# A change to a kernel

A Trainium2 kernel in Tile. Each change is traced through the code before it is run; then its result is given, and at the end why.

## The inputs

From the reference program:

~~~python
D_MODEL = 1024
BATCH = 1
SEQ = 512
DEPTH = 2
N_A_LAYERS = DEPTH // 2
N_B_LAYERS = DEPTH - N_A_LAYERS
EXPAND = 2
D_A = EXPAND * D_MODEL
POOL_WINDOWS = (2, 4, 8, 16)
N_POOL_GROUPS = len(POOL_WINDOWS)
POOL_GW = D_A // N_POOL_GROUPS
ATTN_PAIRS = ((128, 1), (512, 4), (2048, 16))
N_GROUPS = len(ATTN_PAIRS)
N_HEADS = 16
HEAD_DIM = D_MODEL // N_HEADS
D_B = N_HEADS * HEAD_DIM
BLK = 128
DN_ALPHA = (2 * DEPTH) ** 0.25
DN_BETA = (8 * DEPTH) ** -0.25
LN_EPS = 1e-5
NEG_INF = -1e30
DEPTH_2 = 1
MIX_W = 1024
CONV_K = 3
CONV_GROUPS = 8
HEAD_DIM_2 = 64
N_KV = 4
HPG = N_HEADS // N_KV
KV_W = N_KV * HEAD_DIM_2
L_CMP = 32
STRIDE_CMP = 16
CMP_HIDDEN = 128
L_SEL = 64
N_SEL_BLOCKS = 16
WINDOW = 512
Q_BLOCK = 16
CHUNK = 128
GM_GROUPS = 8
GM_GW = MIX_W // GM_GROUPS
N_BRANCH = 3
EPS = 1e-6
NEG = -1e30
A_OFF = 0
A_COLS = 4 * MIX_W
B_OFF = A_OFF + A_COLS
B_COLS = 2 * MIX_W + 6 * KV_W + 3 * N_HEADS
C_OFF = B_OFF + B_COLS
C_COLS = 3 * MIX_W
G_OFF = C_OFF + C_COLS
def setup_inputs(seed=0):
    out = dict(first_inputs(seed))
    for name, value in second_inputs(seed + 1).items():
        if name != "x":
            out[name + "_2"] = value
    for name, value in third_inputs(seed + 2).items():
        if name != "x":
            out[name + "_3"] = value
    return out
def setup_inputs(seed=0):
    import zlib
    import numpy as np
    out = dict(_drawn_inputs(seed))
    spreads = {}
    factors = {'norm2_w_3': 3.184}
    for name, (base, spread) in spreads.items():
        noise = np.random.default_rng([zlib.crc32(name.encode()), seed]).standard_normal(out[name].shape)
        drawn = base * np.exp(spread * noise) if base else spread * noise
        out[name] = __import__('jax').numpy.asarray(drawn.astype(out[name].dtype))
    for name, factor in factors.items():
        out[name] = (out[name] * factor).astype(out[name].dtype)
    return out
~~~

## The kernel

This version passes the check below. Parts that the changes do not touch are left out, as marked.

~~~python
import math
from contextlib import ExitStack
import numpy as np
import concourse.bass as bass
import concourse.tile as tile
from concourse import mybir
F32 = mybir.dt.float32
F32R = mybir.dt.float32r
I32 = mybir.dt.int32
U8 = mybir.dt.uint8
AF = mybir.ActivationFunctionType
ALU = mybir.AluOpType
AX = mybir.AxisListType
PSUM = bass.MemoryType.PSUM
P = 128
S = 512
D = 1024
NT = S // P
KT = D // P
ALPHA = 4.0 ** 0.25
LN_EPS = 1e-5
EPS = 1e-6
NEG = -1e30
POOL_W = (2, 4, 8, 16)
SLOPES_1 = [[2.0 ** (-8.0 * (g * 16 + h + 1) / 48) for h in range(16)] for g in range(3)]
SLOPES_2 = [2.0 ** (-8.0 * (h + 1) / 16) for h in range(16)]
LOG_G_MIN = -math.log(1e-6)
NF = 22
# ... lines 29 to 38 stand in the diff
OFF = 1000000
ATT0 = 120
ATT1 = 0
PVOFF2 = 0
TROFF1 = 0
# ... lines 44 to 50 stand in the diff
class K:
    def __init__(self, ctx, tc, I):
        self.tc, self.nc, self.I = tc, tc.nc, I
        self.tasks, self.cols = [], {}
        self.wlo = self.nc.vector
        ep = ctx.enter_context
        self.const = ep(tc.tile_pool(name="const", bufs=1))
        self.wp = ep(tc.tile_pool(name="wp", bufs=3))
        self.big = ep(tc.tile_pool(name="big", bufs=6))
        self.wk = ep(tc.tile_pool(name="wk", bufs=2))
        self.sm = ep(tc.tile_pool(name="sm", bufs=3))
        self.mmp = ep(tc.tile_pool(name="mmp", bufs=3, space=PSUM))
# ... lines 63 to 65 left out
        self.dr = ep(tc.tile_pool(name="dr", bufs=1, space=bass.MemoryType.DRAM))
    def b16(self, dt=F32, shape=(P, KT, S), name="b"):
        return self.big.tile(list(shape), dt, name=name, tag="b16")
    def f(self, name, shape=(P, S), dt=F32):
        return self.wk.tile(list(shape), dt, name=name, tag="f", bufs=8)
    def qt(self, name, shape=(P, 2, S), dt=F32):
        return self.wk.tile(list(shape), dt, name=name, tag="q", bufs=2)
    def a(self, name, shape=(P, S), dt=F32):
        return self.wk.tile(list(shape), dt, name=name, tag="a", bufs=6)
    def x4(self, name, shape=(P, D), dt=F32):
        return self.wk.tile(list(shape), dt, name=name, tag="x4", bufs=6)
    def small(self, shape, tag="sm", dt=F32, bufs=None):
        return self.sm.tile(list(shape), dt, name=tag, tag=tag, bufs=bufs)
    def mm(self, shape=(P, S), name="mm"):
        return self.mmp.tile(list(shape), F32, name=name, tag="mm")
    def ps_s(self, shape=(P, S)):
        return self.sp.tile(list(shape), F32, name="S", tag="S")
    def ps_t(self, shape=(P, NT, P)):
        return self.tp.tile(list(shape), F32, name="T", tag="T")
    def ps_o(self, shape=(P, S)):
        return self.op.tile(list(shape), F32, name="O", tag="O")
    def col(self, name, shape):
        t = self.const.tile(list(shape), F32, name=name)
# ... lines 89 to 95 stand in the diff
        t = self.x4("row", (P, n))
        self.nc.sync.dma_start(out=t, in_=bass.AP(tensor=ap.tensor, offset=ap.offset, ap=[[0, P], [1, n]]))
        return t
    def wraw(self, src, kt, n):
        r = self.wp.tile([P, kt, n], F32, name="wr", tag="wr", bufs=3)
        self.nc.sync.dma_start(out=r, in_=src)
        return r
    def w(self, src, kt, n=P, offset=None):
        with self.tc.high_priority(offset=offset):
            r = self.wraw(src, kt, n)
            h = self.wp.tile([P, kt, n], F32R, name="wh", tag="wh")
            l = self.wp.tile([P, kt, n], F32R, name="wl", tag="wl")
            self.nc.scalar.activation(h, r, AF.Copy)
            self.wlo.tensor_sub(l, r, h.bitcast(F32))
        return h, l
    def split(self, hi, lo, src):
        self.nc.scalar.activation(hi, src, AF.Copy)
        self.nc.vector.tensor_sub(lo, src, hi.bitcast(F32))
    def prod_a(self, ps, w, x, kt, first=True, last=True, tok=slice(0, S), k0=0):
        mm = self.nc.tensor.matmul
        (wh, wl), (xh, xl) = w, x
        for k in range(kt):
            mm(ps, lhsT=wh[:, k], rhs=xh[:, k0 + k, tok], start=first and k == 0, stop=False)
            mm(ps, lhsT=wh[:, k], rhs=xl[:, k0 + k, tok], start=False, stop=False)
            mm(ps, lhsT=wl[:, k], rhs=xh[:, k0 + k, tok], start=False, stop=last and k == kt - 1)
    def form_a(self, src, x, kt=KT, tok=slice(0, S), n=P, w=None):
# ... lines 122 to 127 stand in the diff
        xh, xl = x
        k = k0
        n = len(ws)
        for i, (wh, wl) in enumerate(ws):
            for kk in range(kts[i]):
                st = first and i == 0 and kk == 0
                en = last and i == n - 1 and kk == kts[i] - 1
                mm(ps, lhsT=sel(xh, k), rhs=wh[:, kk], start=st, stop=False)
                mm(ps, lhsT=sel(xh, k), rhs=wl[:, kk], start=False, stop=False)
                mm(ps, lhsT=sel(xl, k), rhs=wh[:, kk], start=False, stop=en)
# ... lines 138 to 144 left out
    def form_b(self, src, x, evac, sels, kts=(4, 4), k0w=0, k0x=0, pair=True):
        ws = self.w_b(src, k0w, kts)
        n = len(sels)
        i = 0
        while i < n:
            c = 2 if pair and i + 1 < n else 1
            ps = self.mm((P, c, 256))
            for j in range(c):
                self.prod_b(ps[:, j], ws, x, sels[i + j], kts, k0=k0x)
            evac(i, c, ps)
            i += c
    def rsqrt(self, v, n, mult, eps, eng=None):
        e = eng or self.nc.vector
        def fma(out, a, b, y):
# ... lines 159 to 167 stand in the diff
        e.tensor_scalar(xc, x, -0.5 * 0.375 ** 3, 0.0, op0=ALU.mult, op1=ALU.add)
        e.tensor_mul(a, a, x)
        fma(t, a, -10.0 / 3, a)
        fma(y, t, 5.0, y)
        e.tensor_mul(a, y, y)
        e.tensor_mul(a, a, xc)
        fma(y, a, 1.5 * 0.375, y)
        return y
    def mean_rstd(self, halves, eps):
        nc = self.nc
        st = self.small((P, len(halves), 6), "bn")
        for i, h in enumerate(halves):
            nc.vector.bn_stats(st[:, i], h)
# ... lines 181 to 188 stand in the diff
    def ln_stats(self, st, j, y):
        t = self.ps_t()
        for n in range(NT):
            self.nc.tensor.transpose(t[:, n], y[:, n * P:(n + 1) * P], self.ident)
        for n in range(NT):
            self.nc.vector.bn_stats(st[:, n, j], t[:, n])
    def ln_end(self, st, eps):
        mv = self.small((P, NT, 2), "mv4", bufs=1)
        for n in range(NT):
            self.nc.vector.bn_aggr(mv[:, n], st[:, n])
# ... lines 199 to 203 left out
        self.nc.tensor.matmul(ps, lhsT=self.ones.to_broadcast([P, P]), rhs=sq, start=j == 0, stop=j == KT - 1)
# ... lines 205 to 210 left out
    def rms_acc(self, acc, j, x):
        if j == 0:
            self.nc.scalar.activation(acc, x, AF.Square)
        else:
            sq = self.f("sq", (P, x.shape[-1]))
            self.nc.scalar.activation(sq, x, AF.Square)
            self.nc.vector.tensor_add(acc, acc, sq)
    def rms_sum(self, acc, ps=None):
        if ps is None:
            ps = self.mm((P, acc.shape[-1] // P))
# ... lines 221 to 268 stand in the diff
                self.tasks.pop(0)()
    def vec(self, name, i=0):
        o = VECS[name] + i
# ... lines 272 to 284 stand in the diff
    xh, xl = k.b16(F32R, name="xh"), k.b16(F32R, name="xl")
    x = (xh, xl)
    with k.tc.high_priority(offset=FIRST):
        for j in range(8):
            nc.sync.dma_start(out=acc[:, j], in_=k.I["xT"][:, j])
            k.split(xh[:, j], xl[:, j], acc[:, j])
    return acc, x
def block1(k, ctx, w0, acc, x):
    nc, I = k.nc, k.I
    scale_a = k.col("scale_a", (P, 16))
    invc = k.col("invcnt", (P, 16))
    PADW = 16
    st = k.small((P, NT, 8, 6), "bst", bufs=1)
    for half in range(2):
        z = None
        for g in (2 * half, 2 * half + 1):
            w = POOL_W[g]
            pg = k.b16(F32R, shape=(P, 2, 4, S), name="pg")
# ... lines 303 to 347 left out
    for _ in range(CTX_AT[0]):
        next(ctx)
    return acc, h1
def ln_apply(k, l, j, a, mean, rstd, dst=None):
# ... lines 352 to 358 left out
def merge_pair(k, j, o, ml, sg, mg):
# ... lines 360 to 369 left out
    st, m, e, w = sm("st"), sm("mm", 2), sm("ew"), sm("w")
# ... lines 371 to 400 left out
def block1b(k, ctx, acc, h1, x2d):
    nc, I = k.nc, k.I
    R = k.wk.tile([P, 4, P], F32, name="R", tag="cR", bufs=1)
# ... lines 404 to 408 left out
    for j in range(8):
# ... lines 410 to 416 left out
        k.wlo = nc.vector
        q, kk = [None] * 3, [None] * 3
        ps = k.form_a(I["w_in_b"][j], h1)
# ... lines 420 to 423 left out
        ps = k.form_a(I["w_k"][j], h1)
# ... lines 425 to 429 left out
        for g in range(1, 3):
            for nm, dst, src in (("q", q, I["w_in_b"]), ("k", kk, I["w_k"])):
# ... lines 432 to 434 left out
                if nm == "q":
                    nc.scalar.activation(o, i_, AF.Copy, scale=0.125)
                else:
                    nc.vector.tensor_copy(o, i_)
                dst[g] = t
        o, ml = [], []
        for g in range(2):
            po = k.ps_o((P, 2, NT, 64))
            ml.append(k.small((P, NT, 4), f"ml{g}"))
            with k.tc.high_priority(offset=(ATT0, ATT1)[g]):
                for hh in range(2):
# ... lines 446 to 452 stand in the diff
                    for n2 in range(2):
                        sps = k.ps_s((P, 2, 256))
                        sb = k.a("sb", (P, 2, 256))
                        pe = k.a("pe", (P, 2, 256))
                        blocks = []
                        for a in range(2):
                            n = 2 * n2 + a
                            qs = slice(n * P, (n + 1) * P)
# ... lines 461 to 498 left out
        for _ in range(CTX_AT.get(j, 0)):
            next(ctx, None)
    st = k.small((P, NT, 8, 6), "bst", bufs=1)
    for j in range(8):
        ps = k.form_a(I["w_out_b"][j], mg)
        a = acc[:, j]
        nc.vector.scalar_tensor_tensor(a, a, ALPHA, ps, op0=ALU.mult, op1=ALU.add)
        k.ln_stats(st, j, a)
    for _ in range(CTX_AT[9]):
        next(ctx, None)
    mean, rstd = k.ln_end(st, LN_EPS)
    ss = k.mm()
    for j in range(8):
        ln_apply(k, 1, j, acc[:, j], mean, rstd)
        nc.sync.dma_start(out=x2d[:, j], in_=acc[:, j])
        k.rms_add(ss, j, acc[:, j])
    k.xx = k.rms_diag(ss, k.const.tile([P, NT], F32, name="xx"))
    r = k.rms_end(k.xx)
    h = k.b16(F32R, name="h2h"), k.b16(F32R, name="h2l")
    for _ in range(CTX_AT[8]):
# ... lines 519 to 526 stand in the diff
    for j in js:
        th = k.f("th")
        nc.scalar.activation(th, k.form_a(I["w_g2"][8 * i + j], hT), AF.Tanh, scale=0.5)
        ps = k.form_a(I["w_br"][i, j], y)
        if i == 0:
            nc.vector.scalar_tensor_tensor(mT[:, j], th, 1.0, ps, op0=ALU.add, op1=ALU.mult)
        else:
            nc.vector.scalar_tensor_tensor(th, th, 1.0, ps, op0=ALU.add, op1=ALU.mult)
            nc.gpsimd.tensor_add(mT[:, j], mT[:, j], th)
def branch_a(k, hT):
    nc, I = k.nc, k.I
# ... lines 538 to 541 left out
    for j in range(8):
# ... lines 543 to 548 left out
        nc.vector.tensor_scalar(c, u[:, :S], cw[:, j, 0:1], cb[:, j:j + 1], op0=ALU.mult, op1=ALU.add)
        nc.vector.scalar_tensor_tensor(c, u[:, 1:S + 1], cw[:, j, 1:2], c, op0=ALU.mult, op1=ALU.add)
        nc.vector.scalar_tensor_tensor(c, u[:, 2:], cw[:, j, 2:3], c, op0=ALU.mult, op1=ALU.add)
        nc.vector.tensor_mul(c, c, k.form_a(I["w_a2"][j], hT))
        z = k.f("cz")
        nc.scalar.activation(z, k.form_a(I["w_a2"][24 + j], hT), AF.Silu)
        nc.gpsimd.tensor_mul(c, c, z)
        k.split(y[0][:, j], y[1][:, j], c)
        yield
    m.append(k.b16(name="mT"))
# ... lines 559 to 574 stand in the diff
        nc.sync.dma_start(out=kg[:, :, 124], in_=I["pos_c" + nm])
        for tl in range(2):
            ps = k.form_a(I["w_c" + nm][tl], hT)
            for hf in range(2):
                hh = 2 * tl + hf
                v = ps[64 * hf:64 * hf + 64].rearrange("p (j m b) -> p b m j", m=8, b=2)
                for b in range(2):
                    for mh in range(2):
# ... lines 583 to 586 left out
                        else:
                            nc.scalar.activation(o, i_, AF.Copy)
        return kg
    def compress(nm, kg):
        ph = k.mm((P, 125))
        for q in range(4):
            w1 = k.wraw(I[f"w_c{nm}1"][:, 4 * q:4 * q + 4], 4, P)
            for m in range(4):
                mm_i = 4 * q + m
# ... lines 596 to 606 stand in the diff
            pk = pk.rearrange("p (a b j) -> p a b j", a=2, b=2)
            for par in range(2):
# ... lines 609 to 615 stand in the diff
                nc.tensor.matmul(pv, lhsT=hs[:, 2 * kp:2 * kp + 2].rearrange("p a b -> p (a b)"), rhs=w2, start=True, stop=True)
                for i in range(2):
                    nc.vector.tensor_copy(vbd[32 * i:32 * i + 32, kp, i], pv[32 * i:32 * i + 32])
    VV = []
    def values(b):
        t = k.x4("vs", (P, NT, 256))
        k.form_b(I["w_vs"][b], hT, lambda i, c, ps: nc.vector.tensor_copy(t[:, i:i + c], ps), nat)
        VV.append(t)
    k.wlo = nc.gpsimd if PB else nc.vector
    kg = blocks("k"), blocks("v")
    k.wlo = nc.vector
# ... lines 627 to 630 left out
    ps = k.form_a(I["w_gl"], hT, n=48)
    gt = k.f("gt", (48, S))
    nc.scalar.activation(gt, ps, AF.Copy)
# ... lines 634 to 640 stand in the diff
    ON = k.b16(shape=(P, NT, 16, 64), name="ON")
    fill = branch_a(k, hT)
    yA, mA = next(fill)
    lo, hi = slice(0, 64), slice(64, P)
    for kp in range(2):
        KK = []
        for b in range(2):
            ps = k.form_a(I["w_ks"][2 * b + kp], hT)
            kh, kl = k.x4("kh", (P, 2, S), F32R), k.x4("kl", (P, 2, S), F32R)
            for par, src in enumerate((lo, hi)):
# ... lines 651 to 656 left out
        for i in range(4):
# ... lines 658 to 663 left out
            hs = slice(8 * kp + i, 8 * kp + i + 5, 4)
# ... lines 665 to 690 left out
            for par in range(2):
                h = 8 * kp + 4 * par + i
                vs = slice(128 * kp + 64 * par, 128 * kp + 64 * par + 64)
                B = k.f("B")
# ... lines 695 to 729 left out
    for _ in fill:
# ... lines 731 to 761 left out
    for j in range(8):
# ... lines 763 to 773 left out
        k.split(y[0][:, j], y[1][:, j], c)
    branch(k, 2, y, hT, mT)
    mo = k.b16(F32R, name="moh"), k.b16(F32R, name="mol")
    for j in range(8):
        nc.scalar.activation(mo[0][:, j], mT[:, j], AF.Copy, scale=0.5)
        nc.vector.scalar_tensor_tensor(mo[1][:, j], mT[:, j], 0.5, mo[0][:, j].bitcast(F32), op0=ALU.mult, op1=ALU.subtract)
# ... lines 780 to 785 stand in the diff
    oo, uu, xu = sums[0][:, 0], sums[0][:, 1], sums[1][:, 0]
    for j in range(8):
        ps = k.form_a(I["w_out2"][j], mo)
        a = acc[:, j]
        nc.scalar.activation(a, ps, AF.Copy, scale=g[:, j:j + 1])
        k.rms_acc(oo, j, ps)
        k.rms_acc(uu, j, a)
        t = k.f("xu") if j else xu
        nc.vector.tensor_mul(t, a, res[:, j])
        if j:
            nc.vector.tensor_add(xu, xu, t)
    t = k.mm((P, 3, NT))
    for i, s in enumerate((oo, uu, xu)):
        k.rms_sum(s, t[:, i])
    r = k.rsqrt(t[:, 0], NT, 1.0 / D, EPS)
    v = k.small((P, NT), "rs_v")
    nc.vector.tensor_mul(v, t[:, 1], r)
    nc.vector.scalar_tensor_tensor(v, t[:, 2], 2.0, v, op0=ALU.mult, op1=ALU.add)
    nc.vector.tensor_mul(v, v, r)
    nc.vector.tensor_add(v, v, k.xx)
# ... lines 806 to 811 stand in the diff
        nc.vector.tensor_mul(a, a, r)
# ... lines 813 to 818 stand in the diff
    with k.tc.high_priority(offset=OFF):
        for d in range(2):
            nc.vector.tensor_scalar(t[:, d], ps2[d], -40.0, None, op0=ALU.max)
    nc.scalar.activation(sp, t, AF.Exp, scale=-1.0)
# ... lines 823 to 825 left out
def ctx_steps(k):
    nc, I = k.nc, k.I
    CT = 256
    k.ctxd = k.dr.tile([P, 8, 2, P], F32, name="ctxd")
# ... lines 830 to 835 stand in the diff
        nc.sync.dma_start(out=t, in_=I["ctx"][:, 2 * q:2 * q + 2])
        for j in range(2):
            k.rms_acc(ss, 2 * q + j, t[:, j])
    r = k.rms_end(k.rms_sum(ss))
    for q in range(4):
        t = k.f("ctx", (P, 2, CT))
        nc.sync.dma_start(out=t, in_=I["ctx"][:, 2 * q:2 * q + 2])
        nc.vector.tensor_mul(t, t, r[:, None, :].to_broadcast([P, 2, CT]))
        for j in range(2):
# ... lines 845 to 853 stand in the diff
        pf = k.form_a(I["w_f3"][h], x, tok=slice(0, CT))
        pb = k.form_a(I["w_f3"][8 + h], x, tok=slice(0, CT))
        w = k.x4("cx", (P, 4, CT))
        kk, nl = w[:, :2], w[:, 2:]
        decay(k, (pf, pb), kk, nl)
        one = k.ones.to_broadcast([P, CT])
        for d in range(2):
            nc.vector.tensor_tensor_scan(nl[:, d], one, nl[:, d], 0.0, op0=ALU.mult, op1=ALU.add)
        e = k.small((P, 1), "pe_c")
        nc.vector.tensor_scalar(e, nl[:, 0, CT - 1:CT], -1.0, None, op0=ALU.mult)
# ... lines 864 to 874 left out
        for d in range(2):
            for c in range(2):
                nc.tensor.matmul(po[:, d], lhsT=kn[:, 2 * d + c], rhs=vc[:, c, (h % 2) * P:(h % 2 + 1) * P], start=c == 0, stop=c == 1)
        st = kk[:, 0].rearrange("p (d i) -> p d i", i=P)
        nc.scalar.activation(st, po, AF.Copy)
        nc.sync.dma_start(out=k.ctxd[:, h], in_=st)
        yield
LEVELS = (128, 64, 32, 16, 8)
DIAG = 4
BEFORE = "c0 v0 g0 c1 v1 g1 c2 v2 g2 c3 v3 g3"
BESIDE = ("c4 h0 g4", "h1 g5", "h2", "c5 h3 g6", "h4 g7", "h5", "c6 h6 h7", "c7")
def gla_front(k, h, hT, R, rst):
    nc, I = k.nc, k.I
    pf = k.form_a(I["w_f3"][h], hT)
    pb = k.form_a(I["w_f3"][8 + h], hT)
    t, nl = k.x4("kk", (P, 2, S)), k.x4("sp", (P, 2, S))
    decay(k, (pf, pb), t, nl)
    q = k.qt("q3", (P, S))
    nc.scalar.activation(q, k.form_a(I["w_q3"][h], hT), AF.Copy)
# ... lines 894 to 899 left out
    c4 = lambda t: t.rearrange("p (c i) -> p c i", i=P)
# ... lines 901 to 903 left out
def gla_back(k, h, hT, V, R, q, tot, masks, gnw, DB, y):
    nc, I = k.nc, k.I
# ... lines 906 to 914 left out
        for T, r in ((QD, pp[:, d]), (KD, R[:, 2 * d])):
            a, b = (b8(r), pm) if d == 0 else (pm, b8(r))
            nc.vector.tensor_sub(b8(T[:, d]), a, b)
    nc.scalar.activation(QD, QD, AF.Exp, scale=-1.0)
# ... lines 919 to 931 left out
        nc.scalar.activation(E, E, AF.Exp, scale=-1.0)
# ... lines 933 to 939 left out
    A = k.f("A", (P, NT, P))
    nc.scalar.activation(A, psA, AF.Copy)
    cp = nc.vector.copy_predicated
# ... lines 943 to 949 stand in the diff
    for b in range(4):
        cp(A[sub(b), :, sub(b)], m(4, sub(b)), D[sub(b)])
    dec = k.small((P, 2, NT), "dec")
    nc.scalar.activation(dec, tot, AF.Exp)
    QI, KI = (k.a("QI"), k.a("QI")), (k.a("KI"), k.a("KI"))
    nc.scalar.activation(QI[0], pp[:, 0], AF.Exp, scale=-1.0)
    for c in range(NT):
        cs = slice(c * P, (c + 1) * P)
# ... lines 958 to 974 left out
        ps = k.ps_s((P, NT, P))
# ... lines 976 to 986 left out
    ss = k.small((P, NT), "ss4")
# ... lines 988 to 999 left out
def block3(k, hT, x3d, out):
    nc, I = k.nc, k.I
# ... lines 1002 to 1004 left out
    masks = k.const.tile([P, 5, 32], U8, name="masks")
# ... lines 1006 to 1008 left out
    gnw = k.col("gnw", (P, 1))
    dww, dwb = k.colb("dww", (P, 8, 31)), k.col("dwb", (P, 8))
    clw, clb = k.col("clw", (P, 8)), k.col("clb", (P, 8))
    nc.vector.tensor_scalar(dww, dww, 0.5, None, op0=ALU.mult)
    V = k.b16(shape=(P, NT, D), name="V3")
    cyd, gcd, ghd = (k.dr.tile([P, KT, S], F32, name=n) for n in ("cyd", "gcd", "ghd"))
# ... lines 1015 to 1025 stand in the diff
            nc.vector.scalar_tensor_tensor(c, u[:, t:t + S], dww[:, j, t:t + 1], c, op0=ALU.mult, op1=ALU.add)
        k.ln_stats(bst, j, c)
        nc.sync.dma_start(out=cyd[:, j], in_=c)
    def gate(src, j, dst):
        th = k.f("th")
        nc.scalar.activation(th, k.form_a(src[j], hT), AF.Tanh, scale=0.5)
        nc.sync.dma_start(out=dst[:, j], in_=th)
    def value(cc):
        k.form_b(I["w_i3"][cc], hT, lambda i, c, ps: nc.scalar.activation(V[:, i:i + c, cc * 256:(cc + 1) * 256], ps, AF.Copy), nat)
    def run(items):
        for it in items.split():
            n = int(it[1])
            {"c": lambda: conv(n), "v": lambda: value(n), "g": lambda: gate(I["w_gcv"], n, gcd), "h": lambda: gate(I["w_ghg"], n, ghd)}[it[0]]()
    k.wlo = nc.gpsimd if PC else nc.vector
# ... lines 1040 to 1046 stand in the diff
    k.wlo = nc.gpsimd
    st = [gla_front(k, 0, hT, R[:, 0], rst)]
    for j in range(8):
        if j < 7:
            st.append(gla_front(k, j + 1, hT, R[:, (j + 1) % 2], rst))
        with k.tc.high_priority(offset=GBOFF):
            gla_back(k, j, hT, V, R[:, j % 2], *st[j], masks, gnw, DB, y)
        run(BESIDE[j])
    k.wlo = nc.vector
    yT = k.b16(name="yT")
    for j in range(8):
        th = k.f("th")
# ... lines 1059 to 1067 left out
        nc.scalar.activation(c, c, AF.Silu, scale=clw[:, j:j + 1], bias=clb[:, j:j + 1])
        k.split(y[0][:, j], y[1][:, j], c)
    for j in range(8):
        th = k.f("th")
        nc.sync.dma_start(out=th, in_=gcd[:, j])
        nc.vector.scalar_tensor_tensor(th, th, 1.0, k.form_a(I["w_cv_out"][j], y), op0=ALU.add, op1=ALU.mult)
        nc.gpsimd.tensor_add(yT[:, j], yT[:, j], th)
    mo = k.b16(F32R, name="y3h"), k.b16(F32R, name="y3l")
    for j in range(8):
        nc.scalar.activation(mo[0][:, j], yT[:, j], AF.Copy, scale=0.5)
        nc.vector.scalar_tensor_tensor(mo[1][:, j], yT[:, j], 0.5, mo[0][:, j].bitcast(F32), op0=ALU.mult, op1=ALU.subtract)
    res = k.b16(name="x3r")
    for q in range(4):
# ... lines 1081 to 1094 stand in the diff
    ss = k.a("ss")
    def down(c0, nk, ft, j):
        ps = k.form_a(I["w_down"][j, :, c0:c0 + nk], (ft[:, 0], ft[:, 1]), kt=nk)
        a = acc[:, j]
        nc.vector.scalar_tensor_tensor(a, ps, g[:, j:j + 1], a if c0 else res[:, j], op0=ALU.mult, op1=ALU.add)
        if c0 + nk == NF:
            k.rms_acc(ss, j, a)
    todo = []
    for c0, nk in CHUNKS:
        ft = k.b16(F32R, shape=(P, 2, 4, S), name="ft")
        for jj in range(nk):
# ... lines 1106 to 1112 stand in the diff
                a, b = divmod(t, 3)
# ... lines 1114 to 1121 stand in the diff
        todo = [(c0, nk, ft, j) for j in range(8)]
    for t in todo:
        down(*t)
    r = k.rms_end(k.rms_sum(ss))
    for j in range(8):
        a = acc[:, j]
        nc.vector.scalar_tensor_tensor(a, a, fin[:, j:j + 1], r, op0=ALU.mult, op1=ALU.mult)
        nc.sync.dma_start(out=out[:, j], in_=a)
def body(tc, I, out):
    nc = tc.nc
    with ExitStack() as es:
        k = K(es, tc, I)
        w = k.w(I["w_in_a"][0], KT, offset=FIRST)
        x = load_x(k)
# ... lines 1136 to 1157 stand in the diff
    return w.reshape(k // P, P, n // P, P).transpose(2, 1, 0, 3)
# ... lines 1159 to 1167 stand in the diff
    f = np.float32
    p = np.arange(P)[:, None]
    out = {"ident": np.eye(P, dtype=f), "invcnt": np.repeat((1.0 / np.arange(1, 17, dtype=f))[None], P, 0)}
    c = np.arange(256)[None]
    rel = P + p - c
    r0 = np.where((rel >= 0) & (rel <= 128), -rel, NEG)
    c = np.arange(P)[None]
    rel = p - c
    r1 = np.where(rel >= 0, -4 * rel, NEG)
    r2 = np.where((rel >= 0) & (rel % 4 == 0), -4 * rel, NEG)
# ... lines 1178 to 1185 left out
    same = lambda n: si // n == ti // n
# ... lines 1187 to 1191 left out
def pack(i):
    a = {k: np.asarray(v) for k, v in i.items()}
    o = constants()
    x = a["x"][0]
    o["xT"] = x.T.reshape(KT, P, S).transpose(1, 0, 2)
    o["w_in_a"] = pack_a(a["w_in_a"][0])
    o["w_grp_a"] = np.stack([pack_a(a["w_grp_a"][0, g]) for g in range(4)])
    o["scale_a"] = cols(a["scale_a"][0])
    o["w_out_a"] = pack_a(a["w_out_a"][0])
    o["w_k"] = pack_a(a["w_kv"][:, :3072])
# ... lines 1202 to 1211 stand in the diff
    b = w[:, 4096:4096 + 3632]
    q = b[:, :1024].reshape(D, 2, 2, 4, 64).transpose(0, 1, 3, 2, 4).reshape(D, 1024)
    o["w_q2"] = pack_a(q)
    for i, n in enumerate(("w_ck", "w_cv")):
        o[n] = pack_a(b[:, 1024 + 256 * i:1280 + 256 * i])
    o["w_ks"] = pack_a(np.concatenate([b[:, 1536:1792], b[:, 2048:2304]], 1))
    o["w_vs"] = pack_b(np.concatenate([b[:, 1792:2048], b[:, 2304:2560]], 1))
    o["w_z2"] = pack_a(b[:, 2560:3584])
    o["w_gl"] = b[:, 3584:].reshape(KT, P, 48).transpose(1, 0, 2)
# ... lines 1221 to 1223 left out
    for n in ("k", "v"):
        o["pos_c" + n] = a[f"pos_c{n}_2"][0].reshape(16, P).T
        o[f"w_c{n}1"] = a[f"w_c{n}1_2"][0].reshape(16, P, P).transpose(1, 0, 2)
    o["w_ck2"] = np.concatenate([a["w_ck2_2"][0]] * 2, 1)
    o["w_cv2"] = a["w_cv2_2"][0]
    o["conv_w"] = a["conv_w_2"][0].reshape(3, 8, P).transpose(2, 1, 0)
    o["conv_b"] = cols(a["conv_b_2"][0])
    o["ln_g2"], o["ln_b2"] = a["ln_g_2"], a["ln_b_2"]
    o["w_sT"] = a["w_s_2"][0].transpose(2, 0, 1)
    o["b_s"] = a["b_s_2"][0].reshape(1, 1024)
# ... lines 1234 to 1240 stand in the diff
    o["w_f3"] = pack_a(w[:, 1024:3072])
    o["w_i3"] = pack_b(part(3))
    for i, n in ((4, "w_gg3"), (5, "w_cva"), (6, "w_cvb"), (7, "w_ghg"), (8, "w_gcv")):
        o[n] = pack_a(part(i))
    o["gnw"] = cols(a["hg_gnorm_w_3"][0])
    o["w_hg_out"], o["w_cv_out"] = pack_a(a["w_hg_out_3"][0]), pack_a(a["w_cv_out_3"][0])
    o["w_out3"] = pack_a(a["w_out_3"][0])
    o["dww"] = a["cv_dw_w_3"][0].reshape(31, 8, P).transpose(2, 1, 0)
    o["dwb"], o["clw"], o["clb"] = (cols(a[n][0]) for n in ("cv_dw_b_3", "cv_ln_w_3", "cv_ln_b_3"))
# ... lines 1250 to 1258 left out
    I = {n[3:]: nc.dram_tensor(n, v.shape, mybir.dt.from_np(v.dtype), kind="ExternalInput").ap() for n, v in arrays.items()}
# ... lines 1260 to 1264 left out
~~~

## The check

Each version is built for the chip and then run in the instruction-level simulator with its race detector on. The run must end, and the outputs must be finite and agree with the reference within bounds. A version can fail by a data race, a semaphore race, a deadlock, NaN or inf, wrong values, a read of memory that it has not written, or a refusal by the build. The simulator fills memory that was never written with NaN and refuses most reads of bytes that still belong to an earlier tile. Tile gives a tile its slot at its first write; tiles of one tag take their slots in the order in which the code first writes them, while other ready work may be reordered; a deadlock over slots is found when the kernel is built.

## Change 1, to the kernel above

~~~diff
--- before.py
+++ after.py
@@ -29,10 +29,18 @@
 CHUNKS = ((0, 4), (4, 4), (8, 4), (12, 4), (16, 4), (20, 2))
 PVOFF1 = 0
 CTX_J = 5
-CTX_AT = {0: 1, 7: 1, 9: 3, 8: 3}
+CTX_AT = {0: 1, 7: 1, 9: 2, 8: 2}
+CTX_LATE = 6
+LATE_AT = 0
 GBOFF = 250
 HALVES = (slice(0, 64), slice(64, P)), (slice(64, P), slice(0, 64))
 FIRST = 1000000
+NCUT = 5
+NQ = 4
+CMOD = 2, 3, 3
+CONVCUT = 1
+CPOOL = 1
+CUT = slice(0, S // 2), slice(S // 2, S)
 PG = 1
 PB = 1
 PC = 1
@@ -44,7 +52,7 @@
 TROFF2 = 0
 VECS, NVEC = {}, 0
 for _n, _c in (("ln_g", 2), ("ln_b", 2), ("b_ada", 3), ("g_pre", 1), ("g_post", 1), ("b_mod", 6),
-               ("norm1_w", 1), ("norm2_w", 1), ("final_w", 1), ("c2", 1), ("c3", 1), ("cc3", 1)):
+               ("norm1_w", 1), ("norm2_w", 1), ("final_w", 1)):
     VECS[_n], NVEC = NVEC, NVEC + _c
 def bcast(ap, shape):
     return ap.to_broadcast(shape)
@@ -89,7 +97,7 @@
         self.nc.sync.dma_start(out=t, in_=self.I[name])
         return t
     def colb(self, name, shape):
-        t = self.wk.tile(list(shape), F32, name=name, tag="B", bufs=4)
+        t = self.wk.tile(list(shape), F32, name=name, tag="B", bufs=3)
         self.nc.sync.dma_start(out=t, in_=self.I[name])
         return t
     def row(self, ap, n=D):
@@ -122,6 +130,13 @@
         w = w or self.w(src, kt, n)
         ps = self.mm((n, tok.stop - tok.start))
         self.prod_a(ps, w, x, kt, tok=tok)
+        return ps
+    def forms_cut(self, srcs, x):
+        ws = [self.w(s, KT) for s in srcs]
+        ps = [self.mm() for _ in srcs]
+        for tok in CUT:
+            for w, p in zip(ws, ps):
+                self.prod_a(p[:, tok], w, x, KT, tok=tok)
         return ps
     def prod_b(self, ps, ws, x, sel, kts, k0=0, first=True, last=True):
         mm = self.nc.tensor.matmul
@@ -159,9 +174,10 @@
             if eng is None:
                 e.scalar_tensor_tensor(out, a, b, y, op0=ALU.add, op1=ALU.mult)
             else:
+                u = self.small((P, n), "rs_u", bufs=2)
                 e.tensor_scalar(u, a, b, 0.0, op0=ALU.add, op1=ALU.add)
                 e.tensor_mul(out, u, y)
-        x, y, a, t, u, xc = (self.small((P, n), "rs_" + c) for c in ("x", "y", "a", "t", "u", "c"))
+        x, y, a, t, xc = (self.small((P, n), "rs_" + c, bufs=2) for c in "xyatc")
         self.nc.vector.tensor_scalar(x, v, mult, eps, op0=ALU.mult, op1=ALU.add)
         e.tensor_scalar(y.bitcast(I32), x.bitcast(I32), -0.5, float(0x5F3759DF), op0=ALU.mult, op1=ALU.add)
         e.tensor_mul(a, y, y)
@@ -181,8 +197,9 @@
         mv = self.small((P, 2), "mv")
         nc.vector.bn_aggr(mv, st)
         return mv[:, 0:1], self.rsqrt(mv[:, 1:2], 1, 1.0, eps)
-    def bcast_tok(self, src, n=NT):
-        t = self.ps_s((P, n, P))
+    def bcast_tok(self, src, n=NT, t=None):
+        if t is None:
+            t = self.ps_s((P, n, P))
         for i in range(n):
             self.nc.tensor.transpose(t[:, i], src[:, i:i + 1].to_broadcast([P, P]), self.ident)
         return t.rearrange("p a b -> p (a b)")
@@ -221,48 +238,60 @@
         for i in range(ps.shape[-1]):
             self.nc.tensor.matmul(ps[:, i:i + 1], lhsT=acc[:, i * P:(i + 1) * P], rhs=self.ones, start=True, stop=True)
         return ps
-    def rms_end(self, ps, eng=None):
+    def rms_end(self, ps, eng=None, t=None):
         n = ps.shape[-1]
-        return self.bcast_tok(self.rsqrt(ps, n, 1.0 / D, EPS, eng), n)
-    def modulate(self, j, x, r, A, B, dst):
-        t = self.f("md")
-        self.nc.vector.scalar_tensor_tensor(t, x, A[:, j:j + 1], r, op0=ALU.mult, op1=ALU.mult)
-        self.split_add(dst, j, t, B[:, j:j + 1])
-    def split_add(self, dst, j, t, b):
-        hi = dst[0][:, j]
+        return self.bcast_tok(self.rsqrt(ps, n, 1.0 / D, EPS, eng), n, t)
+    def modulate(self, j, x, r, A, B, dst, tok=slice(0, S)):
+        t = self.f("md", (P, tok.stop - tok.start))
+        self.nc.vector.scalar_tensor_tensor(t, x[:, tok], A[:, j:j + 1], r, op0=ALU.mult, op1=ALU.mult)
+        self.split_add(dst, j, t, B[:, j:j + 1], tok)
+    def split_add(self, dst, j, t, b, tok=slice(0, S)):
+        hi = dst[0][:, j, tok]
         self.nc.scalar.activation(hi, t, AF.Identity, bias=b)
-        self.nc.vector.scalar_tensor_tensor(dst[1][:, j], t, b, hi.bitcast(F32), op0=ALU.add, op1=ALU.subtract)
-    def add_vec(self, name, w, b, i, ccol, g=None, one=False):
+        self.nc.vector.scalar_tensor_tensor(dst[1][:, j, tok], t, b, hi.bitcast(F32), op0=ALU.add, op1=ALU.subtract)
+    def halves(self, src, add, norms, finish, cut, mix, pool=True):
+        for j in range(cut):
+            add(j)
+        self.wlo = self.nc.gpsimd if pool else self.nc.vector
+        ws = [self.w(src[j], KT) for j in range(cut, 8)]
+        rest = []
+        for c, tok in enumerate(CUT):
+            for i, w in enumerate(ws):
+                add(cut + i, tok, w)
+                for _ in range(mix[i]):
+                    if rest:
+                        rest.pop(0)()
+            r = norms(c)
+            rest += [lambda j=j, tok=tok, r=r: finish(j, tok, *r) for j in range(8)]
+        for f in rest:
+            f()
+    def vec_input(self, i):
+        def load():
+            src = self.I["crow"][i]
+            self.nc.sync.dma_start(out=self.crow, in_=bass.AP(tensor=src.tensor, offset=src.offset, ap=[[0, P], [1, D]]))
+            self.nc.scalar.activation(self.crow, self.crow, AF.Silu)
+        self.tasks.append(load)
+    def add_vec(self, name, w, b, i, g=None, one=False):
         nc = self.nc
-        dst = self.cols[name] = self.const.tile([P, KT], F32, name="vec_" + name)
-        st = {}
-        def piece(t, q):
-            if q == 0:
-                st["a"] = self.a("ga")
-            a = st["a"]
-            r = self.x4("gr", (P, 2, S))
-            nc.sync.dma_start(out=r, in_=self.I[w][2 * i + t, :, 2 * q:2 * q + 2, :])
-            for j in range(2):
-                s = ccol[:, 2 * q + j:2 * q + j + 1]
-                if q + j == 0:
-                    nc.vector.tensor_scalar(a, r[:, j], s, None, op0=ALU.mult)
-                else:
-                    nc.vector.scalar_tensor_tensor(a, r[:, j], s, a, op0=ALU.mult, op1=ALU.add)
-        def done(t):
-            ps = self.mm((P, 4))
-            for q in range(4):
-                nc.tensor.matmul(ps[:, q:q + 1], lhsT=st["a"][:, q * P:(q + 1) * P], rhs=self.ones, start=True, stop=True)
-            sl = slice(4 * t, 4 * t + 4)
-            o = dst[:, sl]
-            nc.vector.tensor_add(o, ps, self.vec(b, i)[:, sl])
+        o = self.cols[name] = self.const.tile([P, KT], F32, name="vec_" + name)
+        st = []
+        def piece(j):
+            if j == 0:
+                st.append(self.small((P, KT, NQ), "vq", bufs=1))
+            r = self.x4("gr")
+            nc.sync.dma_start(out=r, in_=self.I[w][8 * i + j])
+            for q in range(NQ):
+                sl = slice(q * D // NQ, (q + 1) * D // NQ)
+                nc.vector.tensor_tensor_reduce(out=r[:, sl], in0=r[:, sl], in1=self.crow[:, sl], scale=1.0, scalar=0.0,
+                                               op0=ALU.mult, op1=ALU.add, accum_out=st[0][:, j, q:q + 1])
+        def done():
+            nc.vector.tensor_reduce(o, st[0], axis=AX.X, op=ALU.add)
+            nc.vector.tensor_add(o, o, self.vec(b, i))
             if one:
-                nc.vector.scalar_tensor_tensor(o, o, 1.0, self.vec(*g)[:, sl], op0=ALU.add, op1=ALU.mult)
+                nc.vector.scalar_tensor_tensor(o, o, 1.0, self.vec(*g), op0=ALU.add, op1=ALU.mult)
             elif g:
-                nc.vector.tensor_mul(o, o, self.vec(*g)[:, sl])
-        for t in range(2):
-            for q in range(4):
-                self.tasks.append(lambda t=t, q=q: piece(t, q))
-            self.tasks.append(lambda t=t: done(t))
+                nc.vector.tensor_mul(o, o, self.vec(*g))
+        self.tasks += [lambda j=j: piece(j) for j in range(8)] + [done]
     def bg(self, n):
         for _ in range(n):
             if self.tasks:
@@ -272,13 +301,11 @@
         return self.vecs[:, 8 * o:8 * o + 8]
     def setup(self):
         nc, c = self.nc, self.const
+        self.crow = self.wk.tile([P, D], F32, name="crow", tag="c4", bufs=1)
         self.ident = self.col("ident", (P, P))
         self.ones = c.tile([P, 1], F32, name="ones")
         nc.vector.memset(self.ones, 1.0)
         self.vecs = self.col("vecs", (P, 8 * NVEC))
-        self.sc = c.tile([P, 3, KT], F32, name="sc")
-        o = VECS["c2"]
-        nc.scalar.activation(self.sc, self.vecs[:, 8 * o:8 * o + 24].rearrange("p (a b) -> p a b", a=3), AF.Silu)
 def load_x(k):
     nc = k.nc
     acc = k.b16(name="xT")
@@ -446,7 +473,7 @@
                     h = 2 * j + hh
                     r = slice(64 * hh, 64 * hh + 64)
                     hv = (h % 4) * 64
-                    B = k.wk.tile([P, 2, P], F32, name="B", tag="B", bufs=4)
+                    B = k.wk.tile([P, 2, P], F32, name="B", tag="B", bufs=3)
                     for i in range(2):
                         nc.gpsimd.tensor_scalar(B[:, i], R[:, 2 * g + i], SLOPES_1[g + (i if g else 0)][h], 0.0, op0=ALU.mult, op1=ALU.add)
                     B = B.rearrange("p a b -> p (a b)")
@@ -519,8 +546,6 @@
         next(ctx, None)
     for j in range(8):
         k.modulate(j, acc[:, j], r, k.cols["A2"], k.cols["B2"], h)
-    for _ in ctx:
-        pass
     return h
 def branch(k, i, y, hT, mT, js=range(8)):
     nc, I = k.nc, k.I
@@ -559,16 +584,18 @@
     for j in range(8):
         branch(k, 0, y, hT, m[0], (j,))
         yield
-def block2(k, hT, x2d, x3d):
+def block2(k, ctx, hT, x2d, x3d):
     nc, I = k.nc, k.I
     nat = [lambda t, kk, n=n: t[:, kk, n * P:(n + 1) * P] for n in range(NT)]
     RS = k.wk.tile([P, S], F32, name="RS", tag="cR", bufs=1)
     nc.sync.dma_start(out=RS, in_=I["RS"])
-    RC = k.col("RC", (P, NT, 32))
+    c4 = k.wk.tile([P, 4, P], F32, name="c4", tag="c4", bufs=1)
+    RC = c4[:, 0].rearrange("p (n i) -> p n i", n=NT)
+    nc.sync.dma_start(out=RC, in_=I["RC"])
     vc0 = k.col("cvalid", (P, 1))
-    kcmp = k.const.tile([P, 2, 2, 32], F32, name="kcmp")
+    kcmp = c4[:, 1].rearrange("p (a b i) -> p a b i", a=2, b=2)
     nc.gpsimd.memset(kcmp, 0.0)
-    vbd = k.const.tile([64, 2, 2, 64], F32, name="vbd")
+    vbd = c4[:64, 2:].rearrange("p a (b i) -> p a b i", b=2)
     nc.gpsimd.memset(vbd, 0.0)
     def blocks(nm):
         kg = k.b16(shape=(P, 16, 125), name="kg")
@@ -596,11 +623,11 @@
                 nc.tensor.matmul(ph, lhsT=w1[:, m], rhs=kg[:, mm_i], start=mm_i == 0, stop=mm_i == 15)
         pb = k.small((P, 1), "pb", bufs=2)
         nc.vector.tensor_copy(pb, ph[:, 124:125])
-        hs = k.wk.tile([P, 4, 32], F32, name="hs", tag="B", bufs=4)
+        hs = k.wk.tile([P, 4, 32], F32, name="hs", tag="B", bufs=3)
         nc.vector.memset(hs, 0.0)
         nc.scalar.activation(hs[:, :, :31], ph[:, :124].rearrange("p (h j) -> p h j", h=4), AF.Silu, bias=pb)
         if nm == "k":
-            w2 = k.wk.tile([P, P], F32, name="w2", tag="B", bufs=4)
+            w2 = k.wk.tile([P, P], F32, name="w2", tag="B", bufs=3)
             nc.sync.dma_start(out=w2, in_=I["w_ck2"])
             pk = k.mm((P, P))
             nc.tensor.matmul(pk, lhsT=w2, rhs=hs.rearrange("p a b -> p (a b)"), start=True, stop=True)
@@ -609,7 +636,7 @@
                 rr = slice(64 * par, 64 * par + 64)
                 nc.vector.tensor_copy(kcmp[rr, :, par], pk[rr, :, par])
         else:
-            w2 = k.wk.tile([P, 64], F32, name="w2", tag="B", bufs=4)
+            w2 = k.wk.tile([P, 64], F32, name="w2", tag="B", bufs=3)
             nc.sync.dma_start(out=w2, in_=I["w_cv2"])
             for kp in range(2):
                 pv = k.mm((64, 64))
@@ -634,7 +661,7 @@
     tps = k.ps_t((P, NT, 48))
     for n in range(NT):
         nc.tensor.transpose(tps[:, n], gt[:, n * P:(n + 1) * P], k.ident[:48, :48])
-    gN = k.wk.tile([P, NT, 16, 3], F32, name="gN", tag="B", bufs=4)
+    gN = k.wk.tile([P, NT, 16, 3], F32, name="gN", tag="B", bufs=3)
     gv = gN.rearrange("p n h b -> p n (h b)")
     nc.scalar.activation(gv, tps, AF.Tanh, scale=0.5)
     nc.vector.tensor_scalar(gv, gv, 0.5, 0.5, op0=ALU.mult, op1=ALU.add)
@@ -780,6 +807,7 @@
     res = k.b16(name="x2r")
     for q in range(4):
         nc.sync.dma_start(out=res[:, 2 * q:2 * q + 2], in_=x2d[:, 2 * q:2 * q + 2])
+    next(ctx)
     acc = k.b16(name="acc2")
     g = k.cols["G2"]
     sums = [k.x4("sum", (P, 2, S)), k.x4("sum", (P, 2, S))]
@@ -806,6 +834,9 @@
     nc.vector.tensor_scalar(v, v, 0.0, None, op0=ALU.max)
     r = k.bcast_tok(r)
     r2 = k.rms_end(v, nc.gpsimd)
+    if LATE_AT == 0:
+        for _ in ctx:
+            pass
     h = k.b16(F32R, name="h3h"), k.b16(F32R, name="h3l")
     for j in range(8):
         a = acc[:, j]
@@ -813,6 +844,9 @@
         nc.vector.tensor_add(a, a, res[:, j])
         nc.sync.dma_start(out=x3d[:, j], in_=a)
         k.modulate(j, a, r2, k.cols["A3"], k.cols["B3"], h)
+    if LATE_AT == 1:
+        for _ in ctx:
+            pass
     return h
 def decay(k, ps2, t, sp, tp=None):
     nc = k.nc
@@ -830,6 +864,7 @@
     A, B = k.cols["Ac"], k.cols["Bc"]
     hc = k.b16(F32R, shape=(P, 2, KT, CT), name="hc")
     x = (hc[:, 0], hc[:, 1])
+    keep = k.dr.tile([P, KT, CT], F32, name="hcd")
     ss = k.f("ss", (P, CT))
     for q in range(4):
         t = k.f("ctx", (P, 2, CT))
@@ -845,9 +880,18 @@
             c = 2 * q + j
             nc.scalar.activation(t[:, j], t[:, j], AF.Identity, scale=A[:, c:c + 1], bias=B[:, c:c + 1])
         k.split(x[0][:, 2 * q:2 * q + 2], x[1][:, 2 * q:2 * q + 2], t)
+        nc.sync.dma_start(out=keep[:, 2 * q:2 * q + 2], in_=t)
     yield
     sels = [lambda t, kk, n=n: t[:, kk, n * P:(n + 1) * P] for n in range(2)]
     for h in range(8):
+        if h == CTX_LATE:
+            hc = k.b16(F32R, shape=(P, 2, KT, CT), name="hc")
+            x = (hc[:, 0], hc[:, 1])
+            for q in range(4):
+                t = k.f("ctx", (P, 2, CT))
+                nc.sync.dma_start(out=t, in_=keep[:, 2 * q:2 * q + 2])
+                k.split(x[0][:, 2 * q:2 * q + 2], x[1][:, 2 * q:2 * q + 2], t)
+            yield
         if h % 2 == 0:
             vc = k.qt("vc", (P, 2, 256))
             k.form_b(I["w_i3"][h // 2], x, lambda i, c, ps: nc.scalar.activation(vc[:, i:i + c], ps, AF.Copy), sels)
@@ -943,7 +987,7 @@
     m = lambda i, r=slice(0, P): masks[r, i:i + 1, :].to_broadcast([r.stop - r.start, NT, 32])
     for d in range(2):
         cp(DB[:, d], m(2 + d), psD[:, 2 + d])
-    D = k.wk.tile([P, NT, 32], F32, name="D", tag="B", bufs=4)
+    D = k.wk.tile([P, NT, 32], F32, name="D", tag="B", bufs=3)
     nc.vector.tensor_add(D, DB[:, 0], DB[:, 1])
     for i in range(2):
         cp(D, m(i), psD[:, i])
@@ -1015,11 +1059,12 @@
     bst = k.small((P, NT, 8, 6), "bst", bufs=1)
     def conv(j):
         th = k.a("th")
-        nc.scalar.activation(th, k.form_a(I["w_cvb"][j], hT), AF.Tanh, scale=0.5)
+        pb, pa = k.forms_cut((I["w_cvb"][j], I["w_cva"][j]), hT) if j < CONVCUT else (k.form_a(I["w_cvb"][j], hT), None)
+        nc.scalar.activation(th, pb, AF.Tanh, scale=0.5)
         u = k.f("uc", (P, S + 30))
         nc.gpsimd.memset(u[:, :15], 0.0)
         nc.gpsimd.memset(u[:, S + 15:], 0.0)
-        nc.vector.scalar_tensor_tensor(u[:, 15:S + 15], th, 1.0, k.form_a(I["w_cva"][j], hT), op0=ALU.add, op1=ALU.mult)
+        nc.vector.scalar_tensor_tensor(u[:, 15:S + 15], th, 1.0, pa or k.form_a(I["w_cva"][j], hT), op0=ALU.add, op1=ALU.mult)
         c = k.a("cy")
         nc.vector.tensor_scalar(c, u[:, :S], dww[:, j, 0:1], dwb[:, j:j + 1], op0=ALU.mult, op1=ALU.add)
         for t in range(1, 31):
@@ -1040,7 +1085,7 @@
     run(BEFORE[:5])
     k.wlo = nc.vector
     run(BEFORE[5:])
-    DB = k.wk.tile([P, 2, NT, 32], F32, name="DB", tag="B", bufs=4)
+    DB = k.wk.tile([P, 2, NT, 32], F32, name="DB", tag="B", bufs=3)
     nc.gpsimd.memset(DB, 0.0)
     R = k.b16(shape=(P, 2, 4, S), name="R3")
     y = k.b16(F32R, name="yhgh"), k.b16(F32R, name="yhgl")
@@ -1081,14 +1126,14 @@
         nc.sync.dma_start(out=res[:, 2 * q:2 * q + 2], in_=x3d[:, 2 * q:2 * q + 2])
     ss = k.a("ss")
     g = k.cols["gt1"]
-    for j in range(8):
-        ps = k.form_a(I["w_out3"][j], mo)
-        nc.vector.scalar_tensor_tensor(res[:, j], ps, g[:, j:j + 1], res[:, j], op0=ALU.mult, op1=ALU.add)
-        k.rms_acc(ss, j, res[:, j])
-    r = k.rms_end(k.rms_sum(ss))
     h2 = k.b16(F32R, name="h4h"), k.b16(F32R, name="h4l")
-    for j in range(8):
-        k.modulate(j, res[:, j], r, k.cols["A4"], k.cols["B4"], h2)
+    def add(j, tok=slice(0, S), w=None):
+        ps = k.form_a(I["w_out3"][j], mo, tok=tok, w=w)
+        a = res[:, j, tok]
+        nc.vector.scalar_tensor_tensor(a, ps, g[:, j:j + 1], a, op0=ALU.mult, op1=ALU.add)
+        k.rms_acc(ss[:, tok], j, a)
+    k.halves(I["w_out3"], add, lambda c: (k.rms_end(k.rms_sum(ss[:, CUT[c]])),),
+             lambda j, tok, r: k.modulate(j, res[:, j], r, k.cols["A4"], k.cols["B4"], h2, tok), NCUT, CMOD)
     fw, fb = k.colb("fdw", (P, NF, 9)), k.col("fdb", (P, NF))
     g, fin = k.cols["gt2"], k.vec("final_w")
     acc = k.b16(name="acc3")
@@ -1106,7 +1151,8 @@
             j = c0 + jj
             u = k.x4("up", (P, 10, 66))
             nc.gpsimd.memset(u, 0.0)
-            nc.scalar.activation(u[:, 1:9, 1:65], k.form_a(I["w_up"][j], h2).rearrange("p (a b) -> p a b", a=8), AF.Copy)
+            pu, pg = k.forms_cut((I["w_up"][j], I["w_up"][NF + j]), h2) if j == 0 else (k.form_a(I["w_up"][j], h2), None)
+            nc.scalar.activation(u[:, 1:9, 1:65], pu.rearrange("p (a b) -> p a b", a=8), AF.Copy)
             c = k.f("fc", (P, 8, 64))
             nc.vector.tensor_scalar(c, u[:, 0:8, 0:64], fw[:, j, 0:1], fb[:, j:j + 1], op0=ALU.mult, op1=ALU.add)
             for t in range(1, 9):
@@ -1114,8 +1160,10 @@
                 nc.vector.scalar_tensor_tensor(c, u[:, a:a + 8, b:b + 64], fw[:, j, t:t + 1], c, op0=ALU.mult, op1=ALU.add)
             c2 = c.rearrange("p a b -> p (a b)")
             nc.scalar.activation(c2, c2, AF.Gelu)
-            nc.vector.tensor_mul(c2, c2, k.form_a(I["w_up"][NF + j], h2))
+            nc.vector.tensor_mul(c2, c2, pg or k.form_a(I["w_up"][NF + j], h2))
             k.split(ft[:, 0, jj], ft[:, 1, jj], c2)
+            if j == CPOOL:
+                k.wlo = nc.vector
             for _ in range((0, 2, 3, 3)[jj] if nk == 4 else (2, 6)[jj]):
                 if todo:
                     down(*todo.pop(0))
@@ -1136,22 +1184,24 @@
         k.setup()
         x2d = k.dr.tile([P, KT, S], F32, name="x2d")
         x3d = k.dr.tile([P, KT, S], F32, name="x3d")
-        c2, c3, cc3 = (k.sc[:, i] for i in range(3))
-        for n, i, c, g in (("Bc", 0, cc3, None), ("Ac", 1, cc3, ("norm1_w",))):
-            k.add_vec(n, "w_mod", "b_mod", i, c, g, g is not None)
-        k.add_vec("B2", "w_ada", "b_ada", 0, c2)
-        k.add_vec("A2", "w_ada", "b_ada", 1, c2, ("g_pre",), True)
-        k.add_vec("G2", "w_ada", "b_ada", 2, c2, ("g_post",))
-        k.add_vec("B3", "w_mod", "b_mod", 0, c3)
-        k.add_vec("A3", "w_mod", "b_mod", 1, c3, ("norm1_w",), True)
-        k.add_vec("gt1", "w_mod", "b_mod", 2, c3)
-        k.add_vec("B4", "w_mod", "b_mod", 3, c3)
-        k.add_vec("A4", "w_mod", "b_mod", 4, c3, ("norm2_w",), True)
-        k.add_vec("gt2", "w_mod", "b_mod", 5, c3)
+        k.vec_input(0)
+        k.add_vec("Bc", "w_mod", "b_mod", 0)
+        k.add_vec("Ac", "w_mod", "b_mod", 1, ("norm1_w",), True)
+        k.vec_input(1)
+        k.add_vec("B2", "w_ada", "b_ada", 0)
+        k.add_vec("A2", "w_ada", "b_ada", 1, ("g_pre",), True)
+        k.add_vec("G2", "w_ada", "b_ada", 2, ("g_post",))
+        k.vec_input(2)
+        k.add_vec("B3", "w_mod", "b_mod", 0)
+        k.add_vec("A3", "w_mod", "b_mod", 1, ("norm1_w",), True)
+        k.add_vec("gt1", "w_mod", "b_mod", 2)
+        k.add_vec("B4", "w_mod", "b_mod", 3)
+        k.add_vec("A4", "w_mod", "b_mod", 4, ("norm2_w",), True)
+        k.add_vec("gt2", "w_mod", "b_mod", 5)
         ctx = ctx_steps(k)
         acc, h1 = block1(k, ctx, w, *x)
         h2 = block1b(k, ctx, acc, h1, x2d)
-        h3 = block2(k, h2, x2d, x3d)
+        h3 = block2(k, ctx, h2, x2d, x3d)
         block3(k, h3, x3d, out)
 def pack_a(w):
     k, n = w.shape
@@ -1159,9 +1209,8 @@
 def pack_b(w):
     k, n = w.shape
     return w.reshape(k // P, P, n // 256, 256).transpose(2, 1, 0, 3)
-def pack_c(w):
-    k, n = w.shape
-    return w.reshape(k // P, P, n // S, S).transpose(2, 1, 0, 3)
+def pack_t(w):
+    return w.T.reshape(-1, P, w.shape[0])
 def cols(v):
     return v.reshape(-1, P).T
 def constants():
@@ -1202,10 +1251,11 @@
     o["w_v"] = pack_b(a["w_kv"][:, 3072:])
     o["w_in_b"] = pack_a(a["w_in_b"][0])
     o["w_out_b"] = pack_a(a["w_out_b"][0])
-    o["w_ada"] = pack_c(a["w_ada_2"][0])
+    o["w_ada"] = pack_t(a["w_ada_2"][0])
     vs = {n: a[n + m] for n, m in (("ln_g", ""), ("ln_b", ""), ("b_ada", "_2"), ("g_pre", "_2"), ("g_post", "_2"), ("b_mod", "_3"),
                                    ("norm1_w", "_3"), ("norm2_w", "_3"))}
-    vs.update(final_w=a["final_norm_w_3"], c2=a["c_2"], c3=a["c_3"], cc3=a["c_ctx_3"])
+    vs.update(final_w=a["final_norm_w_3"])
+    o["crow"] = np.stack([a[n].reshape(D) for n in ("c_ctx_3", "c_2", "c_3")])
     o["vecs"] = np.concatenate([cols(vs[n]) for n in VECS], 1)
     w = a["w_in_2"][0]
     o["w_a2"] = pack_a(w[:, :4096])
@@ -1234,7 +1284,7 @@
     o["w_br"] = np.stack([pack_a(a["w_br_2"][0, i]) for i in range(3)])
     o["w_out2"] = pack_a(a["w_out_2"][0])
     o["ctx"] = a["ctx_3"][0].T.reshape(KT, P, 256).transpose(1, 0, 2)
-    o["w_mod"] = pack_c(a["w_mod_3"][0])
+    o["w_mod"] = pack_t(a["w_mod_3"][0])
     w = a["w_in_3"][0]
     part = lambda i: w[:, i * 1024:(i + 1) * 1024]
     o["w_q3"] = pack_a(part(0))
~~~

### Trace

1. Hunks in order.
   - Constants: CTX_AT entries 9 and 8 go 3→2; CTX_LATE, NCUT, CUT and others are new; c2, c3, cc3 leave VECS.
   - Tag "B" goes 4→3 at every printed site.
   - `forms_cut` is new and takes two "mm" banks. The "rs_*" tags get bufs=2, and `u` is allocated per fma call.
   - `bcast_tok`, `rms_end`, `modulate` and `split_add` gain optional arguments; `halves` is new.
   - `add_vec` is rewritten around a broadcast row `crow` (tag "c4") and `tensor_tensor_reduce`; tag "vq" is new.
   - block1b stops draining ctx; block2 takes ctx and puts RC, kcmp, vbd in one `c4` tile.
   - ctx_steps saves its input to DRAM "hcd" and reloads it at h == 6.
   - block3 cuts w_out3, the first conv and the first w_up into token halves.
   - body and pack follow (`pack_t`, `crow`).

2. Does `add_vec` compute the same vector? `pack_t` gives `w.T.reshape(-1, P, k)`, so entry 8*i+j, partition p, is column (8i+j)*128+p of w. The load fills `x4` [128,1024], 4 KiB, the tag's size. Each q multiplies 256 columns by `crow` and sums into `st[0][:, j, q:q+1]`; the reduce over X turns [P,8,4] into [P,8]. All 32 entries are written before `done`. `vec(b, i)` is laid out by `cols` the same way. Operands are SBUF fp32, starting at partition 0. `out` and `in0` are one range at equal offsets, and the Trainium skill's overlap warning concerns shifted ranges in 2-port modes. The vector is unchanged.

3. Who writes `crow`, and with which row? `vec_input(0)` comes before Bc/Ac, (1) before B2/A2/G2, (2) before the rest; the stack order is c_ctx_3, c_2, c_3. Each load overwrites the same tile after the previous pieces' reads, which Tile orders. SiLU runs in place after the DMA. `self.sc` loses its only printed readers.

4. Do vectors exist by their lookups? Old tasks per vector: 2*(4+1)=10. New: 9, plus 3 loads. Ends old/new: Ac 20/19, A2 40/38, G2 50/47, A3 70/66, gt1 80/75, A4 100/93, gt2 110/102. Each ends no later, so the unseen `bg` calls reach them.

5. Can `c4` in block2 deadlock against `crow`, with tag "c4" bufs=1? `c4` is first written by the RC DMA, and needs every crow accessor finished. The `bg` calls lie in left-out lines. Printed lines of block2 and block3 show none, and the task total fell by 8. Nothing printed puts a crow read behind c4.

6. Are the c4 views right? `c4[:, 0]` is 128 columns as 4x32; `c4[:, 1]` is 2x2x32=128; `c4[:64, 2:]` is 64 partitions, 2x(2x64). They are disjoint, kcmp and vbd are memset whole, and the unused upper half of columns 2: is not in any view.

7. ctx count. block1 takes 1; block1b takes 1 at j=0, 1 at j=7, 2 at key 9, 2 at key 8: seven. The first is the preparation, then h=0..5. `next(ctx)` in block2 is the eighth: h==6, new `hc`, reload of four quarters, yield. The final loop does h=6 (even, so a new vc) and h=7. `keep` is written from `t` after its scale and bias, covering all 8 k-tiles; the reload is the same bytes and Tile orders it.

8. Slots of "b16" (6) in block2. First writes: moh, mol, x2r, hc, acc2, h3h, h3l. With mT not yet freed, mT+mo(2)+x2r+hc+acc2 = 6. h3h waits for mo, which ends with the w_out2 loop, and that loop needs only acc2. hc ends with h=7, earlier in the code. No cycle.

9. Could the drain deadlock on PSUM tag "S"? `r` and `r2` are both held when `for _ in ctx` is written, while their readers follow. The sp pool's size is left out. `tensor_mul(a, a, r)` needs only acc2 and r, no new slot, so it is ready whatever ctx waits on, and it frees r. Then only r2 is held, one S tile, the condition under which ctx already ran at CTX_AT[8] beside block1b's r. The drained heads write no tile of "f", and ctx does not need the modulate tiles. That closes through ready work being movable.

10. "B" with three slots. block3: dww lives through all convs, DB through all gla_back, D one at a time: three. D's readers end at `cp(A[...], ..., D[...])` within the head, so the next D proceeds. block2: hs, w2, hs, w2, each released by its own matmuls, then gN, released by its last `tensor_mul`. It fits.

11. "rs" with two slots: in block2, y from the first rsqrt is read by v and by `bcast_tok`, both written before the second rsqrt ends. `u` is written, then read once, per fma. Users in left-out lines cannot be checked.

12. `halves` by hand: j=0..4 whole, then three weights 5,6,7 fill the three wh/wl slots. c=0: three adds over columns 0:256, norms(0) reads `ss[:, 0:256]`, complete over 8 j. rest = 8. c=1: add 5, pop 2; add 6, pop 3; add 7, pop 3; rest is empty. norms(1), then 8 finishes. No `self.w` call happens while the three are held. Each finish reads res columns already summed. `rms_sum` gives (P,2), and bcast yields 256 columns, matching `x[:, tok]`. Only r is in PSUM for that vector instruction.

13. b16 there: the cv y pair, yT, mo(2), x3r are 6; y and yT end before the mo loop finishes, so h2h and h2l find slots while mo is still read. Later res, h2(2), acc3, ft, ft is 6, with mo gone.

14. `forms_cut` writes `p[:, 0:256]` as a finished group, then `p[:, 256:]` with start. The PSUM page says first_mm clears bits over the whole bank, not data; the first group accumulates no more, so its sums stay. Both weights use two of three slots and both outputs two of three banks. `pg` is held until the multiply with no other mm needed. `pa or ...` tests an object of 128 rows.

15. Engines: wlo on gpsimd does `tensor_sub` on SBUF, legal, and returns to vector at j == 1.

16. Space. b16 98304, wp 36864, f 8x2176=17408, q 8192, a 12288, x4 24576, B 3072, cR 2048, c4 4096: 206848 of about 212992. Change: +4096 c4, −1024 B, −512 RC, −512 kcmp, −1024 vbd, −192 sc and vecs, +128 vq, rs tags smaller: below 1 KiB of growth. Printed const and small tiles come to roughly 5 KB; left-out ones prevent a full total. It is tight, not shown over.

17. Weighing: no certain fault was found. The riskiest new access is c4 over crow's slot, closed as far as printed by the shrunken task list; next is the ctx drain with r and r2 held, closed by `nc.vector.tensor_mul(a, a, r)` needing no slot. What remains is deadlock or space through unseen lines. The forecast is a pass.

Verdict before the run: it passes the check (chance of passing: 77 in 100).

### Result

The version deadlocked.

~~~text
DeadlockException: Deadlock detected!
Tile rst_17927 (needed by I-17928, InstDMACopy from kernel.py::1048) is waiting for a slot of tag 'cR' of pool 'wk' (bufs=1); all of that tag's slots are held by RS_9560.
Tile wm_15517 (needed by I-15518, InstDMACopy from kernel.py::772) is waiting for a slot of tag 'x4' of pool 'wk' (bufs=6); all of that tag's slots are held by kh_12691, kh_12732, kl_12692, kl_12733, vs_9728, vs_9877.
Tile mT_12950 (needed by I-13015, InstTensorScalarPtr from kernel.py::557) is waiting for a slot of tag 'b16' of pool 'big' (bufs=6); all of that tag's slots are held by ON_10071, h2h_9419, h2l_9420, hc_9511, yAh_10076, yAl_10077.
Tile mm_13639 (needed by I-13640, InstMatmult from kernel.py::126) is waiting for a slot of tag 'mm' (without tag= or offset=, a tile's tag is its name) of pool 'mmp' (bufs=3); all of that tag's slots are held by mm_12990, mm_13194, mm_13467.
Tile wh_13908 (needed by I-13910, InstActivation from kernel.py::116) is waiting for a slot of tag 'wh' (without tag= or offset=, a tile's tag is its name) of pool 'wp' (bufs=3); all of that tag's slots are held by wh_13635, wh_13667, wh_13700.
Tile wr_14142 (needed by I-14143, InstDMACopy from kernel.py::109) is waiting for a slot of tag 'wr' (without tag= or offset=, a tile's tag is its name) of pool 'wp' (bufs=3); all of that tag's slots are held by wr_13906, wr_13938, wr_14110.
If the tiles on a line above must be live at the same time, raise bufs= for their tag or give some of them another tag.
  line 1311, in kernel: with tile.TileContext(nc) as tc:
~~~

## Trying a fix

The "b16" line decides: `mT` waits while `ON`, `h2h`, `h2l`, `yAh`, `yAl` and `hc_9511` hold all six slots. The other lines likely queue behind it. The printed `next` calls before `block2` number 1+1+1+2+2 = 7, which ends at h=5. Yet 9511 lies between `h2l_9420` and `RS_9560`, so the reload at `CTX_LATE` ran in `block1b`, likely through one more step in a left-out line. After it, four quarters of 4 numbers and eight `modulate` calls of 4 make 48, reaching 9560, so it was the last step of key 8. That `hc` lives until h=7, written after `mT`'s work. `8: 2` set this off. A repair must leave the reload to `next(ctx)` after `x2r`; one step fewer at key 8 does exactly that.

~~~diff
--- before.py
+++ after.py
@@ -30,5 +30,5 @@
 PVOFF1 = 0
 CTX_J = 5
-CTX_AT = {0: 1, 7: 1, 9: 2, 8: 2}
+CTX_AT = {0: 1, 7: 1, 9: 2, 8: 1}
 CTX_LATE = 6
 LATE_AT = 0
~~~

`block1b` then stops after h=5, so no `hc` crosses the attention and `mT` gets the sixth slot. In `block2`, `mT`, `mo` (2), `x2r`, `hc` and `acc2` make six, and `h3h` waits only for `mo`. The patch adds no space. The risks are a hidden second deadlock around the final drain, with `r` and `r2` in tag `S`, and values in `block3`, which the first run never reached. A pass is more likely than not. Chance of passing: 79 in 100.

The patched version passed the check.

The run confirms that the `b16` deadlock is gone and that none showed behind it; the patched version was not run on a chip. The patch cures the fault. It gives up one context step in `block1b`: head 6 moves to the final drain. The extra step was guessed at left-out lines. "`h3h` waits only for `mo`" is false: `mT` ends with the `mo` loop and frees a slot. It is also too strong that a repair "must leave the reload to `next(ctx)`": the drain that stood in `block1b` before the change would also end `hc` before `block2`.

## Why change 1 failed

The rule is a count of live tiles. While the h2 pair, `ON`, the yA pair and `mT` must be live together, `block2` needs all six slots of `b16`, so a suspended context generator may hold none of them there. The rule comes from the `bufs=6` of pool `big`. Before the change, the steps of `CTX_AT` in `block1b` already ran all the generator's heads, so its tile was finished before `block2` wrote its own.

On a chip. The build stops while the instructions are being ordered, so no program exists and nothing reaches a chip.

The trace in hindsight. Step 8 failed. It counted "mT+mo(2)+x2r+hc+acc2 = 6" and began at the `mo` pair; the earlier stretch of `block2`, where the h2 pair, `ON`, the yA pair and `mT` fill the six slots, was never counted. It was assumed that ctx holds nothing between `block1b` and `next(ctx)`. Its sentence "h3h waits for mo" is wrong too, since the slot that `mT` frees serves `h3h`.

The printed code raised the question: the drain leaves `block1b`, while the reload under `if h == CTX_LATE:` ends in a yield that leaves `hc` waiting for heads 6 and 7.

Step 7's placement is also wrong for the failing version. It put the reload at `block2`'s `next(ctx)`, but the tile ids place it in `block1b`, so likely one more advance happened, in a left-out line, than the seven printed. In the patched version the reload falls where step 7 had put it.

Step 9's concern over tag `S` did not show in either run, though the first build stopped before the final drain. Step 17 ranked the wrong tags as riskiest.

To carry over. When a generator's drain is moved past a block, count each tag's slots at that block's peak with every tile the suspended generator still holds or will read, not only from the point where it resumes.
